# A change to a kernel

A Trainium2 kernel in raw Bass. Each change is traced through the code before it is run; then its result is given, and at the end why.

## The inputs

From the reference program:

~~~python
D_MODEL = 1024
BATCH = 1
SEQ = 256
DEPTH = 2
N_HEADS = 16
N_KV_GROUPS = 2
HEADS_PER_GROUP = N_HEADS // N_KV_GROUPS
HEAD_DIM = 64
N_KV_PARTS = 6
N_BRANCH = 3
L_CMP = 32
STRIDE_CMP = 16
L_SLC = 64
N_SEL = 16
WINDOW = 512
Q_CHUNK = 64
CONV_WIDTH = 31
FFN_HIDDEN = -(-(8 * D_MODEL) // (3 * 256)) * 256
EPS = 1e-6
NEG = -1e30
FORCE = 1e9
DEPTH_2 = 1
N_MEM = 256
D_MIX = D_MODEL
ML_HEADS = 4
ML_DH = D_MIX // 2 // ML_HEADS
ML_W = ML_HEADS * ML_DH
ML_CHUNK = 64
CONV_W = 4
FX_HEADS = 8
FX_DH = (D_MIX - ML_W) // FX_HEADS
FX_W = FX_HEADS * FX_DH
Q_BLOCK = 128
X_HEADS = 4
X_DH = D_MODEL // X_HEADS
D_FF = 4 * D_MODEL
IN_SIZES = (2 * ML_W, ML_W, ML_W, ML_HEADS, ML_HEADS, FX_W, FX_W, FX_W, FX_HEADS)
IN_COLS = 4 * ML_W + 2 * ML_HEADS + 3 * FX_W + FX_HEADS
_drawn_inputs = setup_inputs
def setup_inputs(seed=0):
    out = dict(first_inputs(seed))
    for name, value in second_inputs(seed + 1).items():
        if name != "x":
            out[name + "_2"] = value
    return out
def setup_inputs(seed=0):
    import zlib
    import numpy as np
    out = dict(_drawn_inputs(seed))
    spreads = {}
    factors = {'a_ln_b': 3.12,
     'cmp_pos_k': 8.0,
     'b_norm': 4.921,
     'ml_conv_b_2': 8.0,
     'ml_b_i_2': 64.0,
     'ml_b_f_2': 34.936,
     'fx_b_f_2': 26.168,
     'ln_x_2': 5.077,
     'ln_mem_2': 3.583}
    for name, (base, spread) in spreads.items():
        noise = np.random.default_rng([zlib.crc32(name.encode()), seed]).standard_normal(out[name].shape)
        drawn = base * np.exp(spread * noise) if base else spread * noise
        out[name] = __import__('jax').numpy.asarray(drawn.astype(out[name].dtype))
    for name, factor in factors.items():
        out[name] = (out[name] * factor).astype(out[name].dtype)
    return out
~~~

## The kernel

This version passes the check below. Parts that the changes do not touch are left out, as marked.

~~~python
from contextlib import ExitStack
import concourse.bass as bass
from concourse import mybir
F32 = mybir.dt.float32
F32R = mybir.dt.float32r
ACT = mybir.ActivationFunctionType
ALU = mybir.AluOpType
AX = mybir.AxisListType
P = 128
S, D = 256, 1024
TT = S // P
KT = D // P
# ... lines 13 to 24 left out
RAWS, SPLITS = 4, 3
# ... lines 26 to 33 left out
def build_kernel(nc, a, out):
# ... lines 35 to 40 left out
    with ctx:
        def sb(name, shape, dt=F32):
            return ctx.enter_context(nc.sbuf_tensor(name, shape, dt))
        def halves(name, shape):
            return sb(name + "_hi", shape, F32R), sb(name + "_lo", shape, F32R)
        def sem(name):
            return ctx.enter_context(nc.semaphore(name))
        raw = [sb(f"raw{i}", [P, SLOT]) for i in range(RAWS)]
        split_slot = [halves(f"split{i}", [P, SLOT]) for i in range(SPLITS)]
        h = sb("h", [P, TT, D])
        scaled = sb("scaled", [P, TT, D])
        xn = halves("xn", [P, KT, S])
        ffa = halves("ffa", [P, 4, S])
        act = sb("act", [P, 7184])
        actf = act[:, :]
        PAD = TAPS - 1
        u = sb("u", [P, KT, PAD + S])
        v = sb("v", [P, KT, S])
        vf = v[:, :, :].rearrange("p a b -> p (a b)")
        qT = sb("qT", [P, KT, S])
        qTf = qT[:, :, :].rearrange("p a b -> p (a b)")
        gain_row = sb("gain_row", [P, D])
        gain_ml = sb("gain_ml", [P, MLH * MLD])
        ident = sb("ident", [P, P])
        ones = sb("ones", [P, P])
        mean_w = sb("mean_w", [P, P])
        vecT = sb("vecT", [P, P])
        tapT = sb("tapT", [P, KT, TAPS + TAPS2])
        dist8 = sb("dist8", [P, 3 * P])
        dist8c = sb("dist8c", [P, TT, 16])
        causal = sb("causal", [P, 3 * P])
        causalT = sb("causalT", [P, 3 * P])
        valid = sb("valid", [P, 1])
        nhalf = sb("nhalf", [P, 8])
        eps_col = sb("eps_col", [P, 1])
        posT = sb("posT", [P, 2, 32])
        soft = sb("soft", [P, 3, 800])
        softf = soft[:, :, :].rearrange("p a b -> p (a b)")
        pt = sb("pt", [P, 2, 1024])
        ptf = pt[:, :, :].rearrange("p a b -> p (a b)")
        ssq = sb("ssq", [P, 20])
        msq = sb("msq", [P, 20])
        root_diag = sb("root_diag", [P, TT, P])
        rstd = sb("rstd", [P, 20])
        gates = sb("gates", [P, TT, 48])
        phi2 = sb("phi2", [DH, 2, DH])
        hid = sb("hid", [DH, 2, GROUPS * NCMP])
        kcmp = sb("kcmp", [P, GROUPS, NCMP])
        vcmp = sb("vcmp", [NCMP, GROUPS * DH])
        nmax = sb("nmax", [P, 2, 6])
        rsum = sb("rsum", [P, 2, 6])
        coef = sb("coef", [P, 2, 6])
        rcol = sb("rcol", [P, 2, 8])
        den = dist8[:, 0:48].rearrange("p (r n) -> p r n", n=8)
        expm = dist8[:, 48:64].rearrange("p (t n) -> p t n", t=TT)
        gate_bias = sb("gate_bias", [FXH, 3])
        gtok = dist8[:, 64:96].rearrange("p (t n) -> p t n", t=TT)
        bank = [ctx.enter_context(nc.psum_tensor(f"bank{i}", [P, 512], F32)) for i in range(8)]
        def weights_of(i):
            return pt[:, i % 4, :] if i % 4 < 2 else scaled[:, i % 4 - 2, :]
        def scores_of(i):
            return soft[:, i % 4, :] if i % 4 < 3 else gain_row[:, 0:800]
        vecs = ptf[:, 0:P]
        taps = vf[0:TAPS + TAPS2, 0:D]
        pos = ptf[0:32, 256:512]
        pw2_row = qT[0:1, 0:4, :].rearrange("p a b -> p (a b)")
        QUAD, NQ = 32, P // 32
        ROUNDS, SPAN = 8, S + 28
# ... lines 109 to 114 stand in the diff
        quad_taps = ptf[:, 512:512 + NQ * KT * ROUNDS].rearrange("p (a f j) -> p a f j", a=NQ, f=KT)
        quad_one = ptf[:, 768:768 + QUAD]
        window = ptf[:, 0:2 * 32 * 2 * NCMP].rearrange("p (b l g n) -> p b l g n", b=2, l=32, g=GROUPS)
        BIAS = 416
        biases = actf[:, 0:HEADS * BIAS].rearrange("p (h c) -> p h c", c=BIAS)
        k2 = vf[:, 0:1024].rearrange("p (g b k) -> p g b k", g=GROUPS, b=2)
        vtok = vf[:, 1024:1536].rearrange("p (t b c) -> p t b c", t=TT, b=2)
        memk = actf[:, 0:2048].rearrange("p (f m) -> p f m", m=S)
        memv = actf[:, 2048:4096].rearrange("p (t c) -> p t c", t=TT)
        MLV = MLD + 1
        mlv = actf[:, 4096:4096 + TT * MLH * MLV].rearrange("p (t h c) -> p t h c", t=TT, c=MLV)
        mlo = actf[:, 5136:6160].rearrange("p (t c) -> p t c", t=TT)
        fxv = actf[:, 6160:7184].rearrange("p (t c) -> p t c", t=TT)
        row = scaled[0:FXH, :, :].rearrange("p a b -> p (a b)").rearrange("p (r t) -> p r t", t=S)
        memraw = actf[:, 0:2048].rearrange("p (t n) -> p t n", t=TT)
        uf = u[:, :, :].rearrange("p a b -> p (a b)")
        num = uf[:, 1024:1024 + TT * MLH * MLV].rearrange("p (i c) -> p i c", c=MLV)
        mlsq = uf[:, 0:TT * MLH * MLD].rearrange("p (i c) -> p i c", c=MLD)
        NSA_PIECES = [slice(256, 271), slice(0, 128), slice(128, 256),
                      slice(272, 287), slice(288, 544), slice(544, 800)]
        raw_loaded = [sem(f"raw_loaded{i}") for i in range(RAWS)]
        split_hi = sem("split_hi")
        split_lo = sem("split_lo")
        slots_used = sem("slots_used")
        x_loaded = [sem("x_loaded0"), sem("x_loaded1")]
        vecs_loaded = sem("vecs_loaded")
        taps_loaded = sem("taps_loaded")
        vecs_loaded_pool = sem("vecs_loaded_pool")
        vecs_loaded_sp = sem("vecs_loaded_sp")
        small_loaded = sem("small_loaded")
        mem_loaded = sem("mem_loaded")
        gains_loaded = sem("gains_loaded")
        last_gain_loaded = sem("last_gain_loaded")
        xn_hi = sem("xn_hi")
        ffa_hi = sem("ffa_hi")
        ffa_ready = sem("ffa_ready")
        conv_link = sem("conv_link")
        quad_set = sem("quad_set")
        quad_taps_turned = sem("quad_taps_turned")
# ... lines 154 to 159 stand in the diff
        o_hi = sem("o_hi")
        gates_copied = sem("gates_copied")
        out_stored = sem("out_stored")
        pool_step = sem("pool_step")
        consts_built = sem("consts_built")
        bias_built = sem("bias_built")
        h_ready = sem("h_ready")
        ss_ready = sem("ss_ready")
        ms_ready = sem("ms_ready")
        rstd_ready = sem("rstd_ready")
        root_diag_ready = sem("root_diag_ready")
        turned = sem("turned")
        xn_ready = sem("xn_ready")
        acc_done = sem("acc_done")
        out_ready = sem("out_ready")
        pre_turned = sem("pre_turned")
        pre_copied = sem("pre_copied")
        up_done = sem("up_done")
        gate_act = sem("gate_act")
        glu_done = sem("glu_done")
        conv_out = sem("conv_out")
        stat_done = sem("stat_done")
        centred = sem("centred")
        squared = sem("squared")
        squares_summed = sem("squares_summed")
        halved = sem("halved")
        std_ready = sem("std_ready")
        normed = sem("normed")
        silu_ready = sem("silu_ready")
        pads_zero = sem("pads_zero")
        kv_done = sem("kv_done")
        window_zero = sem("window_zero")
        window_ready = sem("window_ready")
        kv_dve = sem("kv_dve")
        kv_act = sem("kv_act")
        phi_done = sem("phi_done")
        q_done = sem("q_done")
        q_ready = sem("q_ready")
        score_done = sem("score_done")
        shifted = sem("shifted")
        exp_done = sem("exp_done")
        dve_link = sem("dve_link")
        act_link = sem("act_link")
        inverse_ready = sem("inverse_ready")
        coef_ready = sem("coef_ready")
        weighed = sem("weighed")
        p_turned = sem("p_turned")
        pt_dve = sem("pt_dve")
        pt_act = sem("pt_act")
        pv_done = sem("pv_done")
        o_ready = sem("o_ready")
        in2_done = sem("in2_done")
        in2_act = sem("in2_act")
        in2_dve = sem("in2_dve")
        conv4_done = sem("conv4_done")
        qk_ready = sem("qk_ready")
        rows_done = sem("rows_done")
        cols_turned = sem("cols_turned")
        xkv_done = sem("xkv_done")
        xkv_act = sem("xkv_act")
        ml_score = sem("ml_score")
        ml_shift = sem("ml_shift")
        ml_exp = sem("ml_exp")
        ml_weight = sem("ml_weight")
        ml_num = sem("ml_num")
# ... lines 225 to 232 left out
        def chunk(stage, parts, by=None, to_split=True, cols=SLOT):
# ... lines 234 to 238 left out
        def kn(s, n, k=KT):
# ... lines 240 to 242 left out
        def wide(stage, w, start, width, by=None):
            chunk(stage, [(lambda s: kn(s, width), by_rows(w)[:, :, start:start + width])], by,
                  cols=KT * width)
        def pair(stage, w, start, other, by):
            chunk(stage, [(lambda s, b=b: kn(s, 256)[:, :, P * b:P * b + P], by_rows(w)[:, :, c:c + P])
                          for b, c in enumerate((start, other))], by)
# ... lines 249 to 258 left out
        UP0 = {"pw1": 0, "ffn0": KT, "ffn1": KT + FT, "ff": KT + 2 * FT}
        for c in range(KT):
# ... lines 261 to 274 left out
        for b, name in enumerate(("phi_k_w1", "phi_v_w1")):
# ... lines 276 to 293 left out
        chunk("rows", [(lambda s: kn(s, 16)[:, :, 0:8], by_rows(w_in2)[:, :, 2048:2056]),
                       (lambda s: kn(s, 16)[:, :, 8:16], by_rows(w_in2)[:, :, 3592:3600])], (in2_done, 12), cols=KT * 16)
        for c in range(4):
            wide("xkv_k", a["w_xkv_2"][0], 256 * c, 256, (xkv_done, c + 1))
        for c in range(2):
            half_rows("xkv_v", a["w_xkv_2"][0], D + 512 * c, (xkv_done, 4 + 2 * c + 2))
        residual("out2", a["w_out_2"][0], 16)
        for c in range(4):
            wide("xq", a["w_xq_2"][0], 256 * c, 256, (q_done, 5 + c + 1))
        residual("xo", a["w_xo_2"][0], 20)
        for g in range(17):
            if g < 16:
                wide("ff_in", a["w_ff1_2"][0], 256 * g, 256, (up_done, UP0["ff"] + g + 1))
            if g:
                tall("ff_out", a["w_ff2_2"][0], 2 * g - 2, 28, D_FF // P)
        nth = [sum(is_split[:c]) for c in range(len(chunks))]
        of_split = [c for c in range(len(chunks)) if is_split[c]]
        def loads_through(c):
            return 16 * sum(len(chunks[i]) for i in range(c % RAWS, c + 1, RAWS))
        def lo_count(c):
            return split_lo, nth[c] + 1
        def splitter(emit):
            at = [0]
            def through(c):
                while at[0] <= min(c, len(chunks) - 1):
                    if is_split[at[0]]:
                        emit(at[0], nth[at[0]])
                    at[0] += 1
            return through
        stage_before = {FFN0: "pw2", NSA: "ffn0_out", FFN1: "b_out", MID: "ffn1_out", CROSS: "out2",
                        FF: "xo", LAST: "ff_out"}
        def last_before(k):
            return chunk_of[stage_before[k]][-1]
        turning = [CONV, FFN0, NSA, FFN1, IN2, MEM, CROSS, FF]
        gains = {CONV: [("a_norm", 0)], FFN0: [("ffn_norm", 0)], NSA: [("kv_norm", 0), ("b_norm", 0)],
                 FFN1: [("ffn_norm", 8)], IN2: [("ln1_2", 0)], MEM: [("ln_mem_2", 0)],
                 CROSS: [("ln_x_2", 0)], FF: [("ln2_2", 0)]}
        xn_before, n = {}, 0
        for k in turning:
            xn_before[k] = n
            n += 4 * len(gains[k])
        h_order = [FFN0, NSA, FFN1, MID, IN2, CROSS, FF, LAST]
        residuals = [FFN0, NSA, FFN1, MID, CROSS, FF, LAST]
        def h_count(k, t):
            return TT * h_order.index(k) + t + 1
        def ends(k):
            if k in (NSA, MID, LAST):
                return [(t, c) for t in range(TT) for c in range(2)]
            return [(t, c) for c in range(2) for t in range(TT)]
        def tok(t):
            return slice(P * t, P * t + P)
        block = ctx.enter_context(nc.Block())
        vec_loads, tap_loads = [], []
        for name, rows in VECS:
            s = a[name]
            vec_loads.append((vecs[col[name]:col[name] + rows, :],
                              s.rearrange("(k p) -> k p", p=P) if len(s.shape) == 1 else
                              s.rearrange("a (k p) -> (a k) p", p=P)))
        tap_loads.append((taps[0:TAPS, :], a["a_dw_w"][0]))
        tap_loads.append((taps[TAPS:TAPS + TAPS2, :], a["ml_conv_w_2"][0]))
        for b, name in enumerate(("cmp_pos_k", "cmp_pos_v")):
            for g in range(2):
                tap_loads.append((pos[:, P * b + DH * g:P * b + DH * g + DH], a[name]))
        pool_loads, act_loads, sp_loads = vec_loads[0:3], vec_loads[3:9], vec_loads[9:]
        @block.sync
        def _(sp):
# ... lines 360 to 387 stand in the diff
                    for dst, src in sp_loads:
                        sp.dma_start(dst, src).then_inc(vecs_loaded_sp, 16)
                    for dst, src in tap_loads:
                        sp.dma_start(dst, src).then_inc(taps_loaded, 16)
            for t in range(TT):
                sp.wait_ge(out_ready, t + 1)
                sp.dma_start(out[0].rearrange("(t p) n -> p t n", p=P)[:, t, :],
                             scaled[:, t, :]).then_inc(out_stored, 16)
            sp.wait_ge(out_stored, 32)
        @block.gpsimd
        def _(pool):
            nc.gpsimd.memset(ident[:, :], 0.0).then_inc(pool_step, 1)
            nc.gpsimd.memset(nhalf[:, :], -0.5).then_inc(pool_step, 1)
            nc.gpsimd.memset(eps_col[:, :], EPS).then_inc(pool_step, 1)
            pool.wait_ge(pool_step, 3)
            nc.gpsimd.affine_select(out=ident[:, :], in_=ident[:, :], compare_op=ALU.not_equal, fill=1.0,
                                    base=0, pattern=[[-1, P]], channel_multiplier=1).then_inc(consts_built, 1)
            for dst, src in pool_loads:
                pool.dma_start(dst, src).then_inc(vecs_loaded_pool, 16)
            def root(k):
                for t in range(TT):
                    c = TT * k + t
                    pool.wait_ge(ss_ready, c + 1)
                    nc.gpsimd.tensor_scalar(msq[:, c:c + 1], ssq[:, c:c + 1], EPS, None,
                                            ALU.add).then_inc(ms_ready, 1)
                    pool.wait_ge(ms_ready, c + 1)
                    nc.gpsimd.tensor_tensor(rstd[:, c:c + 1], msq[:, c:c + 1], nhalf[:, 0:1],
                                            ALU.pow).then_inc(rstd_ready, 1)
            root(CONV)
            nc.gpsimd.memset(mean_w[:, :], 1.0 / D).then_inc(pool_step, 1)
            nc.gpsimd.memset(causal[:, :], 0.0).then_inc(pool_step, 1)
            nc.gpsimd.memset(causalT[:, :], 0.0).then_inc(pool_step, 1)
            nc.gpsimd.memset(valid[:, :], 1.0).then_inc(pool_step, 1)
            nc.gpsimd.memset(ones[:, :], 1.0).then_inc(pool_step, 1)
            nc.gpsimd.iota(dist8[:, 0:P], pattern=[[8, P]], base=0, channel_multiplier=-8,
                           allow_small_or_imprecise_dtypes=True).then_inc(pool_step, 1)
            nc.gpsimd.iota(dist8[:, P:3 * P], pattern=[[8, 2 * P]], base=-8 * P, channel_multiplier=-8,
                           allow_small_or_imprecise_dtypes=True).then_inc(pool_step, 1)
            nc.gpsimd.iota(dist8c[:, :, :], pattern=[[-8 * P, 2], [128, 16]], base=8 * 31,
                           channel_multiplier=-8, allow_small_or_imprecise_dtypes=True).then_inc(pool_step, 1)
            pool.wait_ge(pool_step, 11)
            def mask(m, pattern, base, step):
                nc.gpsimd.affine_select(out=m, in_=m, compare_op=ALU.is_ge, fill=NEG, base=base,
                                        pattern=pattern, channel_multiplier=step).then_inc(consts_built, 1)
            for m in (dist8, causal):
                mask(m[:, 0:P], [[-1, P]], 0, 1)
                mask(m[:, P:3 * P], [[-1, 2 * P]], P, 1)
            mask(dist8c[:, :, :], [[P, 2], [-16, 16]], -31, 1)
            mask(causalT[:, 0:2 * P], [[1, 2 * P]], 0, -1)
            mask(causalT[:, 2 * P:3 * P], [[1, P]], 0, -1)
            nc.gpsimd.affine_select(out=valid[:, :], in_=valid[:, :], compare_op=ALU.is_ge, fill=0.0,
                                    base=-31, pattern=[[0, 1]], channel_multiplier=1).then_inc(consts_built, 1)
            root(FFN0)
            pool.wait_ge(h_ready, h_count(FFN0, 1))
            pool.wait_ge(consts_built, 9)
            for i in range(HEADS):
                slope = 2.0 ** (-8.0 * (i + 1) / HEADS)
                nc.gpsimd.tensor_scalar(biases[:, i, 0:3 * P], dist8[:, :], slope, None, ALU.mult)
                nc.gpsimd.tensor_scalar(biases[:, i, 3 * P:3 * P + 32],
                                        dist8c[:, :, :].rearrange("p a b -> p (a b)"), slope, None,
                                        ALU.mult).then_inc(bias_built, 1)
            pool.wait_ge(h_ready, h_count(NSA, 0))
            nc.gpsimd.memset(ptf[:, 0:2 * 32 * 2 * NCMP], 0.0).then_inc(window_zero, 1)
            for k in (NSA, FFN1, MID, IN2, MEM):
                root(k)
            pool.wait_ge(ml_sq, 1)
            nc.gpsimd.tensor_scalar(den[:, 4, :], den[:, 3, :], 1.0 / MLD, EPS, ALU.mult,
                                    ALU.add).then_inc(ml_ms, 1)
            pool.wait_ge(ml_ms, 1)
            nc.gpsimd.tensor_tensor(den[:, 5, :], den[:, 4, :], nhalf[:, :], ALU.pow).then_inc(ml_rstd, 1)
            for k in (CROSS, FF, LAST):
                root(k)
        @block.scalar
        def _(sc):
            for dst, src in act_loads:
                sc.dma_start(dst, src).then_inc(vecs_loaded, 16)
            def split(c, m):
                sc.wait_ge(raw_loaded[c % RAWS], loads_through(c))
                if m >= SPLITS:
                    sc.wait_ge(*freed[of_split[m - SPLITS]])
                n = used_cols[c]
                nc.scalar.activation(split_slot[m % SPLITS][0][:, 0:n], raw[c % RAWS][:, 0:n],
                                     ACT.Copy).then_inc(split_hi, 1)
            through = splitter(split)
            def squares(k, src, ready, together=False):
                idx = turning.index(k) if k in turning else None
                def diagonal(t):
                    if idx:
                        sc.wait_ge(turned, 4 * idx)
                    sc.wait_ge(rstd_ready, TT * k + t + 1)
                    nc.scalar.activation(root_diag[:, t, :], ident[:, :], ACT.Copy,
                                         scale=rstd[:, TT * k + t:TT * k + t + 1]).then_inc(root_diag_ready, 1)
                for t in range(TT):
                    ready(t)
                    nc.scalar.activation(scaled[:, t, :], src[:, t, :], ACT.Square, scale=D ** -0.5,
                                         accum_out=ssq[:, TT * k + t:TT * k + t + 1]).then_inc(ss_ready, 1)
                    if idx is not None and not together:
                        diagonal(t)
                for t in range(TT if together else 0):
                    diagonal(t)
            def h_squares(k):
                if k in stage_before:
                    through(last_before(k) + 2)
                squares(k, h, lambda t: sc.wait_ge(h_ready, h_count(k, t)))
            def take_hi(k, which=0):
                name, off = gains[k][which]
                for n in range(4):
                    if which == 0:
                        sc.wait_ge(turned, 4 * turning.index(k) + n + 1)
                    for kt in (2 * n, 2 * n + 1):
                        g = col[name] + off + kt
                        x = nc.scalar.activation(xn[0][:, kt, :], bank[n][:, S * (kt % 2):S * (kt % 2) + S], ACT.Copy,
                                                 scale=vecT[:, g:g + 1])
                    x.then_inc(xn_hi, 1)
                if k in stage_before and which == 0:
                    through(last_before(k) + 3)
            sc.wait_ge(consts_built, 1)
            squares(CONV, h, lambda t: sc.wait_ge(x_loaded[t], 16), together=True)
# ... lines 506 to 511 stand in the diff
                if ft >= 4:
                    sc.wait_ge(glu_done, ft - 3)
# ... lines 514 to 519 stand in the diff
            sc.dma_start(pw2_row, a["a_pw2_b"]).then_inc(small_loaded, 16)
            sc.wait_ge(pads_zero, 1)
            for b, (name, m) in enumerate((("fx_b_f_2", FXH), ("ml_b_f_2", MLH), ("ml_b_i_2", MLH))):
                sc.dma_start(gate_bias[0:m, b:b + 1], a[name].rearrange("a n -> n a")).then_inc(small_loaded, 16)
            sc.dma_start(gain_ml[:, :], a["ml_norm_2"].broadcast_to([P, MLH * MLD])).then_inc(gains_loaded, 16)
            for n, ft in enumerate(CONV_PE):
                sc.wait_ge(quad_done, n + 1)
                nc.scalar.activation(v[:, ft, :], bank[4 + n % 4][:, 0:S], ACT.Identity,
                                     bias=vecT[:, col["a_dw_b"] + ft:col["a_dw_b"] + ft + 1]
                                     ).then_inc(conv_out, 1)
            for j in range(2):
                sc.wait_ge(centred, j + 1)
                nc.scalar.activation(actf[:, D * j:D * j + D], vf[:, D * j:D * j + D],
                                     ACT.Square).then_inc(squared, 1)
            sc.wait_ge(stat_done, 2)
            nc.scalar.activation(softf[:, 0:S], bank[1][:, 0:S], ACT.Sqrt, bias=eps_col[:, :]).then_inc(std_ready, 1)
            for ft in range(KT):
                sc.wait_ge(normed, ft // 2 + 1)
                nc.scalar.activation(v[:, ft, :], v[:, ft, :], ACT.Silu,
                                     bias=vecT[:, col["a_ln_b"] + ft:col["a_ln_b"] + ft + 1],
                                     scale=vecT[:, col["a_ln_g"] + ft:col["a_ln_g"] + ft + 1]
                                     ).then_inc(silu_ready, 1)
            def ffn_act(which):
                stage = f"ffn{which}"
                for ft in range(FT):
                    through(chunk_of[stage + "_in"][ft] + 2)
                    n, b = UP0[stage] + ft, slice(S * (ft % 4), S * (ft % 4) + S)
                    sc.wait_ge(up_done, n + 1)
                    nc.scalar.activation(softf[:, b], bank[ft % 4][:, 0:S], ACT.Silu).then_inc(gate_act, 1)
                    sc.wait_ge(glu_done, n + 1)
                    if ft >= 4:
                        sc.wait_ge(*freed[chunk_of[stage + "_out"][ft // 2 - 2]])
                    nc.scalar.activation(ffa[0][:, ft % 4, :], ptf[:, b], ACT.Copy).then_inc(ffa_hi, 1)
            h_squares(FFN0)
            take_hi(FFN0)
            ffn_act(0)
            h_squares(NSA)
            take_hi(NSA)
            def nsa_exp(i):
                s = scores_of(i)
                sc.wait_ge(shifted, i + 1)
                for n, piece in enumerate(NSA_PIECES):
                    x = nc.scalar.activation(s[:, piece], s[:, piece], ACT.Exp, scale=-1.0,
                                             bias=nmax[:, i % 2, n:n + 1], accum_out=rsum[:, i % 2, n:n + 1])
                x.then_inc(exp_done, 1)
            sc.wait_ge(kv_done, 3)
            take_hi(NSA, 1)
            through(chunk_of["q"][0])
            for half in range(2):
                nc.scalar.activation(k2[DH * half:DH * half + DH, 1, :, :].rearrange("p b k -> p (b k)"),
                                     bank[5][DH:P, :], ACT.Copy).then_inc(kv_act, 1)
            through(chunk_of["q"][1])
            sc.wait_ge(phi_done, 2)
            nc.scalar.activation(hid[:, :, :].rearrange("p b n -> p (b n)"), bank[7][0:DH, 0:4 * NCMP],
                                 ACT.Silu).then_inc(kv_act, 1)
            sc.wait_ge(q_done, 1)
            nc.scalar.activation(gates[:, :, :].rearrange("p t c -> p (t c)"), bank[4][:, 0:96],
                                 ACT.Sigmoid).then_inc(q_ready, 1)
            for b in range(4):
                through(min(chunk_of["q"][b] + 2, chunk_of["q"][3] + 1))
                if b == 3:
                    nsa_exp(0)
                sc.wait_ge(q_done, b + 2)
                nc.scalar.activation(qTf[:, 512 * b:512 * b + 512], bank[Q_BANK[b]][:, :],
                                     ACT.Copy).then_inc(q_ready, 1)
# ... lines 585 to 625 left out
            for b in range(4):
                through(chunk_of["ml_qk"][b] + 2)
                sc.wait_ge(in2_done, b + 1)
                nc.scalar.activation(u[:, 2 * b:2 * b + 2, PAD:PAD + S],
# ... lines 630 to 632 left out
            for ft in range(KT):
# ... lines 634 to 743 left out
            for g in range(D_FF // S):
# ... lines 745 to 749 left out
                sc.wait_ge(glu_done, n + 1)
# ... lines 751 to 756 left out
        def _(ve):
# ... lines 758 to 764 left out
            def split(c, m):
                ve.wait_ge(split_hi, m + 1)
                n, (hi, lo) = used_cols[c], split_slot[m % SPLITS]
                less_hi(lo[:, 0:n], raw[c % RAWS][:, 0:n], hi[:, 0:n]).then_inc(split_lo, 1)
# ... lines 769 to 780 left out
            def add(k):
                last = last_before(k)
                through(last + 1)
                for n, (t, c) in enumerate(ends(k)):
                    if t and c == (0 if k in (NSA, MID, LAST) else 1):
                        through(last + 2)
                    ve.wait_ge(acc_done, 4 * residuals.index(k) + n + 1)
# ... lines 788 to 792 left out
            nc.vector.memset(u[:, :, 0:PAD], 0.0).then_inc(pads_zero, 1)
            for r in range(RING):
                nc.vector.memset(quad_u[P - QUAD:P, r, :, SPAN - 1:SPAN], 0.0).then_inc(quad_set, 1)
# ... lines 796 to 800 left out
            def glu_pw1(ft):
# ... lines 802 to 804 left out
                nc.vector.scalar_tensor_tensor(
                    out=u[:, ft, PAD:PAD + S], in0=bank[ft % 4][:, 0:S], scalar=vecT[:, b:b + 1],
                    in1=softf[:, S * (ft % 4):S * (ft % 4) + S], op0=ALU.add, op1=ALU.mult).then_inc(glu_done, 1)
            glu_pw1(0)
            ve.wait_ge(pre_turned, 2)
            nc.vector.tensor_copy(tapT[:, :, :].rearrange("p k c -> p (k c)"),
                                  bank[5][:, 0:KT * (TAPS + TAPS2)]).then_inc(pre_copied, 1)
# ... lines 812 to 815 left out
            for g in range(NQ):
                q = slice(QUAD * g, QUAD * g + QUAD)
# ... lines 818 to 820 left out
            link(nc.vector.tensor_copy(quad_taps[:, :, :, :].rearrange("p a f j -> p (a f j)"),
                                       bank[7][:, 0:NQ * KT * ROUNDS]))
            link(nc.vector.memset(quad_taps[P - QUAD:P, :, :, ROUNDS - 1:ROUNDS], 0.0))
            def quad_weights(n):
                if n >= RING:
                    ve.wait_ge(quad_done, n - RING + 1)
                shape = [P, NQ, ROUNDS, QUAD]
                nc.vector.tensor_tensor(quad_w[:, n % RING, :, :, :],
                                        quad_taps[:, :, CONV_PE[n], :].unsqueeze(3).broadcast_to(shape),
# ... lines 830 to 832 left out
            for ft in range(2, KT):
                tasks.append(lambda ft=ft: glu_pw1(ft))
                if ft - 2 < len(CONV_PE):
                    tasks.append(lambda n=ft - 2: quad_weights(n))
            tasks += [lambda j=j: through(chunk_of["pw2"][j]) for j in range(3)]
            ve.wait_ge(glu_done, 2)
            taps_done, tap_done = 0, {}
            for j in range(TAPS):
# ... lines 841 to 844 left out
                for ft in CONV_DVE:
                    tap, dst, src = tapT[:, ft, j:j + 1], v[:, ft, :], u[:, ft, j:j + S]
                    b = col["a_dw_b"] + ft
                    if j == 0:
                        ve.wait_ge(glu_done, ft + 1)
# ... lines 850 to 899 left out
            def glu(which):
                stage = f"ffn{which}"
                for ft in range(FT):
# ... lines 903 to 905 left out
                    nc.vector.tensor_tensor(ptf[:, b], bank[ft % 4][:, S:2 * S], softf[:, b],
                                            ALU.mult).then_inc(glu_done, 1)
# ... lines 908 to 938 left out
            def nsa_shift(i):
# ... lines 940 to 943 left out
                for n, piece in enumerate(NSA_PIECES):
# ... lines 945 to 963 left out
            def nsa_weigh(i):
                ve.wait_ge(coef_ready, i + 1)
                for n, piece in enumerate(NSA_PIECES):
# ... lines 967 to 1012 left out
            for group in range(2):
                through(chunk_of["ml_qk"][2 * group + 1] + 2)
                ve.wait_ge(in2_act, 2 * group + 2)
                for j in range(TAPS2):
                    for f in range(4):
                        ft = 4 * group + f
                        src = u[:, ft, PAD - TAPS2 + 1 + j:PAD - TAPS2 + 1 + j + S]
# ... lines 1020 to 1132 left out
            def row_weigh(n, i, pieces, buffer):
                ve.wait_ge(exp_done, n + 1)
                link(nc.vector.reciprocal(coef[:, i % 2, 0:2], rsum[:, i % 2, 0:2]))
                for t, piece in enumerate(pieces):
# ... lines 1137 to 1195 left out
            for g in range(D_FF // S):
# ... lines 1197 to 1199 left out
                nc.vector.scalar_tensor_tensor(out=ptf[:, b], in0=bank[g % 4][:, :], scalar=0.0,
                                               in1=softf[:, 512 * (g % 3):512 * (g % 3) + 512],
                                               op0=ALU.max, op1=ALU.mult).then_inc(glu_done, 1)
# ... lines 1203 to 1214 left out
        def _(te):
            mm = nc.tensor.matmul
            turn_of = [0]
            def weights(stage, n, k, unsplit=False):
# ... lines 1219 to 1221 left out
                if not is_split[c]:
                    te.wait_ge(raw_loaded[c % RAWS], loads_through(c))
                    return c, raw[c % RAWS]
# ... lines 1225 to 1232 left out
            def part(pair, *index):
                return [x[index] for x in pair]
            ALL = slice(None)
            def turn(k, src=h):
                idx = turning.index(k)
                for t in range(TT):
                    te.wait_ge(root_diag_ready, TT * idx + t + 1)
                    for kt in range(KT):
# ... lines 1241 to 1244 left out
            def features(dst, w, c0, ready=None):
                for kt in range(KT):
                    if ready is not None and kt % 2 == 0:
                        te.wait_ge(xn_ready, ready + kt // 2 + 1)
                    x = mm3(dst, part(w, ALL, kt, slice(c0, c0 + P)), part(xn, ALL, kt, ALL),
                            kt == 0, kt == KT - 1)
                return x
            def tokens(dst, w, cols, t, k0=0, k1=KT, first=True, ready=None, left=None):
                for kt in range(k0, k1):
                    if ready:
                        te.wait_ge(*ready(kt))
                    x = mm3(dst, part(left, ALL, kt - k0, tok(t)) if left else part(xn, ALL, kt, tok(t)),
                            part(w, ALL, kt - k0, cols),
                            kt == 0 and first, kt == KT - 1)
                return x
            def feature_pair(stage, n, b, before=None, ready=None):
                c, w = weights(stage, n, KT)
# ... lines 1262 to 1265 left out
                used(c, x)
            def by_token(stage, n, b0, b1, each=None):
                for half in range(2):
                    c, w = weights(stage, n + half, 4)
                    for t, b in enumerate((b0, b1)):
                        x = tokens(bank[b][:, :], w, ALL, t, 4 * half, 4 * half + 4)
                        if half and each:
                            x.then_inc(each, 1)
                    if not (half and each):
                        used(c, x)
            def residual_product(stage, bias=False, ready=None, free=None, heads_in=None):
                for col_half in range(2):
                    for half in range(2):
                        c, w = weights(stage, 2 * col_half + half, 4)
                        for t in range(TT):
                            dst = bank[4 + 2 * t + col_half][:, :]
                            if t and free and col_half == half == 0:
                                te.wait_ge(*free)
                            if bias and half == 0:
                                mm(dst, ones[0:1, :], pw2_row[0:1, 512 * col_half:512 * col_half + 512],
                                   start=True, stop=False)
                            x = tokens(dst, w, ALL, t, 4 * half, 4 * half + 4, first=not bias,
                                       ready=ready if col_half == 0 and t == 0 else None,
                                       left=heads_in if half else None)
                            if half:
                                x.then_inc(acc_done, 1)
                        if half == 0:
                            used(c, x)
            def down(stage, g, count, ready):
                c, w = weights(stage, g, 2)
                te.wait_ge(ffa_ready, ready)
                for t in range(TT):
                    for half in range(2):
                        for q in range(2):
                            kt = 2 * g + q
                            x = mm3(bank[4 + 2 * t + half][:, :], part(ffa, ALL, kt % 4, tok(t)),
                                    part(w, ALL, q, slice(512 * half, 512 * half + 512)),
                                    kt == 0, kt == count - 1)
                        if kt == count - 1:
                            x.then_inc(acc_done, 1)
                if 2 * g + 2 < count:
                    used(c, x)
            te.wait_ge(consts_built, 1)
            te.wait_ge(vecs_loaded, 16 * len(act_loads))
            te.wait_ge(vecs_loaded_pool, 16 * len(pool_loads))
            te.wait_ge(vecs_loaded_sp, 16 * len(sp_loads))
            nc.tensor.transpose(bank[4][:, 0:P], vecs, ident[:, :]).then_inc(pre_turned, 1)
            turn(CONV)
            def turn_taps():
                te.wait_ge(taps_loaded, 16 * len(tap_loads))
                m = TAPS + TAPS2
                for k in range(KT):
                    x = nc.tensor.transpose(bank[5][:, m * k:m * k + m], taps[:, P * k:P * k + P], ident[0:m, 0:m])
                x.then_inc(pre_turned, 1)
                for b in range(2):
                    x = nc.tensor.transpose(bank[6][:, 32 * b:32 * b + 32], pos[:, P * b:P * b + P], ident[0:32, 0:32])
                x.then_inc(pre_turned, 1)
            def turn_quads():
                te.wait_ge(pre_copied, 2)
                for q in range(NQ):
                    for g in range(NQ):
                        x = mm(bank[7][QUAD * g:QUAD * g + QUAD, KT * ROUNDS * q:KT * ROUNDS * q + KT * ROUNDS],
                               ident[:, QUAD * q:QUAD * q + QUAD], tapT[:, :, g:g + 4 * ROUNDS:4],
                               start=True, stop=True)
                x.then_inc(quad_taps_turned, 1)
# ... lines 1331 to 1337 stand in the diff
                    for q in range(NQ):
                        x = mm(bank[4 + n % 4][QUAD * q:QUAD * q + QUAD, 0:S], quad_w[:, slot, q, j, :],
                               quad_u[:, slot, q, 4 * j:4 * j + S], start=j == 0, stop=j == ROUNDS - 1)
                x.then_inc(quad_done, 1)
            for ft in range(KT):
                feature_pair("pw1", ft, ft % 4, (glu_done, ft - 3) if ft >= 4 else None,
                             xn_before[CONV] if ft == 0 else None)
                if ft == 0:
                    turn_taps()
                if ft == 1:
                    turn_quads()
                if 4 <= ft < KT - 1:
                    conv(ft - 4)
            for n in range(3, len(CONV_PE)):
                conv(n)
            def mean(ft, dst, src, stage):
                x = mm(dst, mean_w[:, :], src, start=ft == 0, stop=ft == KT - 1)
                if ft == KT - 1:
                    x.then_inc(stat_done, 1)
            te.wait_ge(pads_zero, 2)
            te.wait_ge(consts_built, 9)
            te.wait_ge(glu_done, KT)
            order = sorted(range(KT), key=lambda ft: (CONV_PE + CONV_DVE).index(ft))
            for n, ft in enumerate(order):
                if ft in CONV_PE:
                    te.wait_ge(conv_out, CONV_PE.index(ft) + 1)
                else:
                    te.wait_ge(conv_dve, CONV_DVE.index(ft) + 1)
                x = mm(bank[0][:, 0:S], mean_w[:, :], v[:, ft, :], start=n == 0, stop=n == KT - 1)
            x.then_inc(stat_done, 1)
            te.wait_ge(squares_summed, 1)
            mm(bank[1][:, 0:S], mean_w[:, :], actf[:, 0:S], start=True, stop=True).then_inc(stat_done, 1)
            te.wait_ge(small_loaded, 16 * 6)
            residual_product("pw2", bias=True, ready=lambda kt: (silu_lo, kt // 2 + 1))
            def ffn(k, which):
                stage = f"ffn{which}"
                turn(k)
                for g in range(FC + 1):
                    if g < FC:
                        for ft in (2 * g, 2 * g + 1):
                            feature_pair(stage + "_in", ft, ft % 4,
                                         (glu_done, UP0[stage] + ft - 3) if ft >= 4 else None,
                                         xn_before[k] if ft == 0 else None)
                    if g:
                        down(stage + "_out", g - 1, FT, FT * which + 2 * g)
            ffn(FFN0, 0)
            turn(NSA)
            feature_pair("kv", 0, 4, ready=xn_before[NSA])
            feature_pair("kv", 1, 5)
            c, w = weights("kv", 2, KT)
            for t in range(TT):
                x = tokens(bank[6][:, S * t:S * t + S], w, ALL, t)
            used(c, x)
            te.wait_ge(window_ready, 8)
            for b in range(2):
                c, w = weights("phi", b, 1)
                w = w[:, :].rearrange("p (l e) -> p l e", e=DH)
                for l in range(32):
                    x = mm(bank[7][0:DH, 2 * NCMP * b:2 * NCMP * b + 2 * NCMP], w[:, l, :],
                           window[:, b, l, :, :].rearrange("p g n -> p (g n)"), start=l == 0, stop=l == 31)
                used(c, x)
            lanes = [slice(0, DH), slice(DH, P)]
            def nsa_score(p):
                if p:
                    te.wait_ge(shifted, 2 * p)
# ... lines 1403 to 1413 left out
            c, w = weights("gates", 0, KT)
# ... lines 1415 to 1488 left out
            c, w = weights("rows", 0, KT)
# ... lines 1490 to 1502 left out
            for b, r in enumerate((1, 2)):
# ... lines 1504 to 1525 left out
            te.wait_ge(qk_ready, KT)
# ... lines 1527 to 1644 left out
            for g in range(D_FF // S + 1):
                if g < D_FF // S:
                    feature_pair("ff_in", g, g % 4, (glu_done, UP0["ff"] + g - 3) if g >= 4 else None,
# ... lines 1648 to 1655 left out
def kernel(**inputs):
# ... lines 1657 to 1661 left out
    for name in _INS:
        arrays[f"in_{name}"] = np.ascontiguousarray(inputs[name])
        aps[name] = nc.dram_tensor(f"in_{name}", arrays[f"in_{name}"].shape, F32, kind="ExternalInput").ap()
    out = nc.dram_tensor("out", (1, S, D), F32, kind="ExternalOutput").ap()
# ... lines 1666 to 1668 left out
~~~

## The check

Each version is built for the chip and then run in the instruction-level simulator with its race detector on. The run must end, and the outputs must be finite and agree with the reference within bounds. A version can fail by a data race, a semaphore race, a deadlock, NaN or inf, wrong values, a read of memory that it has not written, or a refusal by the build. The simulator fills memory that was never written with NaN and refuses most reads of bytes that still belong to an earlier tile. The race detector takes semaphore waits and drains, with what follows from them, as order. Queue order serves between TensorE's matmuls and transposes, except in the row-tile case below; on another engine it does not order a compute instruction's write after an earlier compute instruction's read, whatever the distance. It also counts as data races, when nothing orders them, two engines on one PSUM bank and 32-partition quadrant, reads included; two matmuls from different row tiles of one tiling mode into one bank and quadrant; and two Pool instructions in which different Q7 cores both read or both write the same 16 partitions, the cores being counted from each operand's start partition. A wait on an engine's compute instruction covers its earlier compute instructions. Most reads of SBUF or PSUM bytes last written under another tensor's name are refused, padding included.

## Change 1, to the kernel above

~~~diff
--- before.py
+++ after.py
@@ -109,6 +109,7 @@
         CONV_DVE = [0, 1]
         CONV_PE = [2, 3, 4, 5, 6, 7]
         RING = 3
+        u_rows = nc.dram_tensor("u_rows", (KT, P, PAD + S), F32, kind="Internal").ap()
         quad_u = actf[:, 0:RING * NQ * SPAN].rearrange("p (r a x) -> p r a x", a=NQ, x=SPAN)
         at = RING * NQ * SPAN
         quad_w = actf[:, at:at + RING * NQ * ROUNDS * QUAD].rearrange("p (r a j c) -> p r a j c", a=NQ, j=ROUNDS, c=QUAD)
@@ -154,6 +155,7 @@
         quad_built = sem("quad_built")
         quad_loaded = [sem(f"quad_loaded{i}") for i in range(RING)]
         quad_done = sem("quad_done")
+        u_stored = sem("u_stored")
         conv_dve = sem("conv_dve")
         silu_hi = sem("silu_hi")
         silu_lo = sem("silu_lo")
@@ -360,28 +362,29 @@
             for t in range(TT):
                 sp.dma_start(h[:, t, :], a["x"][0].rearrange("(t p) n -> p t n", p=P)[:, t, :]
                              ).then_inc(x_loaded[t], 16)
-            def shift_copies(n):
-                ft, slot = CONV_PE[n], n % RING
-                sp.wait_ge(glu_done, ft + 1)
+            def shifted_copies(ft):
+                n = CONV_PE.index(ft)
+                slot = n % RING
+                sp.wait_ge(u_stored, 16 * (n + 1))
                 if n == 0:
                     sp.wait_ge(quad_set, RING)
                 if n >= RING:
                     sp.wait_ge(quad_done, n - RING + 1)
                 for g in range(NQ):
                     w = SPAN - (g == NQ - 1)
-                    for q in range(NQ):
-                        sp.dma_start(quad_u[QUAD * g:QUAD * g + QUAD, slot, q, 0:w],
-                                     u[QUAD * q:QUAD * q + QUAD, ft, g:g + w]).then_inc(quad_loaded[slot], 16)
-            conv_at = {ft + RAWS + 1: n for n, ft in enumerate(CONV_PE)}
+                    sp.dma_start(quad_u[QUAD * g:QUAD * g + QUAD, slot, :, 0:w],
+                                 u_rows[ft].rearrange("(a c) x -> c a x", c=QUAD)[:, :, g:g + w]
+                                 ).then_inc(quad_loaded[slot], 16)
+            conv_at = {8: [2], 9: [3], 10: [4], 11: [5], 12: [6, 7]}
             for c, parts in enumerate(chunks):
+                for ft in conv_at.get(c, []):
+                    shifted_copies(ft)
                 if c >= RAWS:
                     last = c - RAWS
                     if is_split[last]:
                         sp.wait_ge(*lo_count(last))
                     else:
                         sp.wait_ge(*freed[last])
-                if c in conv_at:
-                    shift_copies(conv_at[c])
                 for place, src in parts:
                     sp.dma_start(place(raw[c % RAWS]), src).then_inc(raw_loaded[c % RAWS], 16)
                 if c == 0:
@@ -506,6 +509,9 @@
             through(0)
             sc.wait_ge(pre_copied, 1)
             take_hi(CONV)
+            def store_row(ft):
+                sc.wait_ge(glu_done, ft + 1)
+                sc.dma_start(u_rows[ft], u[:, ft, :]).then_inc(u_stored, 16)
             for ft in range(KT):
                 through(chunk_of["pw1"][ft] + 2)
                 sc.wait_ge(up_done, ft + 1)
@@ -514,6 +520,9 @@
                 nc.scalar.activation(softf[:, S * (ft % 4):S * (ft % 4) + S], bank[ft % 4][:, S:2 * S], ACT.Sigmoid,
                                      bias=vecT[:, col["a_pw1_b"] + 8 + ft:col["a_pw1_b"] + 9 + ft]
                                      ).then_inc(gate_act, 1)
+                if ft - 1 in CONV_PE:
+                    store_row(ft - 1)
+            store_row(KT - 1)
             through(chunk_of["pw2"][2])
             for b, name in enumerate(("phi_k_w2", "phi_v_w2")):
                 sc.dma_start(phi2[:, b, :], a[name]).then_inc(small_loaded, 16)
@@ -1331,7 +1340,7 @@
             def conv(n):
                 slot = n % RING
                 te.wait_ge(quad_built, n + 1)
-                te.wait_ge(quad_loaded[slot], 16 * NQ * NQ * (n // RING + 1))
+                te.wait_ge(quad_loaded[slot], 16 * NQ * (n // RING + 1))
                 if n >= 4:
                     te.wait_ge(conv_out, n - 3)
                 for j in range(ROUNDS):
~~~

### Trace

1. The diff, in order.
   - A DRAM tensor `u_rows` (8, 128, 286), internal, is added.
   - A semaphore `u_stored` is added.
   - SP: `shift_copies` becomes `shifted_copies(ft)`. It waits on `u_stored` instead of `glu_done`. Four DMAs per row now read `u_rows` into `quad_u`, where there were sixteen reading `u`.
   - SP: `conv_at` is now {8:[2], 9:[3], 10:[4], 11:[5], 12:[6,7]}, and the copies come before the raw slot wait.
   - ACT: `store_row(ft)` is defined. It waits `glu_done >= ft+1` and stores `u[:, ft, :]` to `u_rows[ft]`, with +16 on `u_stored`.
   - ACT: row ft-1 is stored after each sigmoid when ft-1 is in `CONV_PE`, and row 7 after the loop.
   - TensorE: the `quad_loaded` wait becomes `16 * NQ * (n // RING + 1)`.

2. Shapes. PAD is TAPS-1 = 30 and S = 256, so a row has 286 columns; SPAN = 284. For g = 0, 1, 2, w = 284 and the reads end at 284, 285 and 286. For g = 3, w = 283 and the read ends at 286. None leaves the row. The source view `"(a c) x -> c a x"` with c = 32 is [32, 4, w]. The destination `quad_u[32g:32g+32, slot, :, 0:w]` is [32, 4, w], with partitions in dim 0 and later dims inside the row, as the Trainium skill's SBUF page requires. Element (c, a, x) is u[32a+c, ft, g+x], the value that the old copy for q = a placed there. The last dim is contiguous and both sides are F32. The view is legal.

3. Who writes the bytes of `u_rows`? Each of rows 2 to 7 is stored whole, all 286 columns. Rows 0 and 1 are neither stored nor read. The source pads come from `memset(u[:, :, 0:PAD], 0.0)` on DVE, before every `glu_pw1`. The wait `glu_done >= ft+1` covers earlier DVE instructions, so pads and body are both in place for the store. The last column of quadrant 3 in `quad_u` is still set by the memset behind `quad_set`, and n = 0 still waits `quad_set >= 3`.

4. The `quad_loaded` counts. Each round on a slot adds 4·16 = 64. TensorE waits 64 for n = 0, 1, 2 and 128 for n = 3, 4, 5. A slot's second round is issued only after `quad_done >= n-2`, and conv(n-3) has by then waited for the first 64. So the two rounds never overlap in flight. This count closes.

5. Could the new SP positions deadlock?
   - At c = 8, SP needs store 2, which ACT issues in ft = 3 after `through(5)`. Chunk 5 is already loaded.
   - At c = 9 it needs store 3 (ft = 4, `through(6)`), and at c = 10 store 4 (ft = 5, `through(7)`).
   - At c = 11 it needs store 5 (ft = 6, `through(8)`). Chunk 8 has been issued by then. It also needs `quad_done >= 1`, from conv(0) after pw1 pair 4.
   - At c = 12 it needs store 6 (ft = 7, `through(9)`), then store 7 after the loop with `glu_done >= 8`, along with `quad_done >= 2` and `>= 3`.
   - DVE's `quad_weights(5)` follows `glu_pw1(7)` in the task list, so store 7 does not wait on it. `quad_weights(3)` and `(4)` need only conv(0) and conv(1), whose copies sit at c = 8 and 9.

   The printed waits show no cycle. The bodies of `glu_pw1` and the task pacing are left out.

6. The `u_stored` counts. SP waits `sp.wait_ge(u_stored, 16 * (n + 1))`, that is 16, 32, 48, 64, 80, 96. The increments come from separate DMAs issued by ACT: store 2 in ft = 3, store 3 in ft = 4, store 4 in ft = 5, store 5 in ft = 6, store 6 in ft = 7 and store 7 last. Can store 3 be in flight while SP waits for 16 on behalf of store 2?

7. What ACT does between stores 2 and 3: `through(6)`, `up_done >= 5`, the line `if ft >= 4: sc.wait_ge(glu_done, ft - 3)`, the sigmoid, and `glu_done >= 4`. ACT itself does not wait on `u_stored`. `up_done` for ft = 4 needs chunk 4, banks and `xn`, none of which follows SP's c = 8 position. Chunk 6 is loaded at c = 6. `glu_done >= 4` is DVE's `glu_pw1(3)`, whose printed inputs are bank, vector and sigmoid data. Nothing printed makes store 3 wait for store 2 to complete.

8. Does a later place supply the order? Store 4 is issued in ft = 5 after `through(7)`, and chunk 7 comes before SP's first `u_stored` wait. The first ACT step that depends on that wait is `through(8)` in ft = 6, because chunk 8's load follows `shifted_copies(2)` on SP. So stores 2, 3 and 4 may all be outstanding when SP looks for 16. The pattern continues later: when SP waits 32 or 48, the next store can already have been issued.

9. Does the shared ACT queue order the completions? The Trainium skill's DMA page states that HWDGE completion is not FIFO per issuing engine. It adds that two DMAs in flight on one semaphore can satisfy a threshold with increments of the later one, and it asks for one semaphore per in-flight slot. Here `u_stored >= 16` can be reached by a mix of stores 2 and 3, for instance 12 engines of one and 4 of the other. The wait for row 2 can therefore be met by different increments. If it passes early, the four SP reads of `u_rows[2]` race the store's DRAM write.

10. The other shared DMA semaphores among the printed lines do not have this form. `vecs_loaded`, `taps_loaded`, `small_loaded` and `out_stored` are waited at their full totals, and `x_loaded` has one semaphore per tile. `raw_loaded` is split by slot, with reuse behind the slot's release. The final `u_stored >= 96` is a full total and sound; the five thresholds below it are not.

11. Space and reuse. `u_rows` is DRAM and takes no SBUF. `u` is rewritten by the later ACT activations of the `ml_qk` stage, far behind SP's wait for 96 and the convolution that depends on it. That reuse is not the problem.

12. Weighing. Shapes, pads, `quad_loaded` and the printed wait graph hold. The fault is the partial wait on `u_stored` with several unordered stores outstanding, and it is met first at SP's c = 8 wait for 16. A possible data race on `u_rows` follows from the same gap and ranks behind it, since the ambiguous wait precedes the read. The forecast is a semaphore race; the remaining doubt is whether the detector treats one queue's stores as ordered.

Verdict before the run: it fails with a semaphore race (chance of passing: 14 in 100).

### Result

The version failed with a semaphore race.

~~~text
SemaphoreRace: Activation (I-700) increments semaphore 128:u_stored from 16 to 32 and is not ordered after SP (I-86)'s wait for it >= 16, which can be met by Activation (I-692) (incremented it to 16) and also by this update: on hardware the wait may pass after either.
~~~

## Trying a fix

Steps 6 to 9 found this fault. SP (I-86) waits `u_stored` >= 16 for row 2; Activation I-692 raises it to 16 and I-700, likely row 3's store, to 32. The repair must give each of the six stores its own count.

~~~diff
--- before.py
+++ after.py
@@ -156,5 +156,5 @@
         quad_loaded = [sem(f"quad_loaded{i}") for i in range(RING)]
         quad_done = sem("quad_done")
-        u_stored = sem("u_stored")
+        u_stored = [sem(f"u_stored{i}") for i in range(len(CONV_PE))]
         conv_dve = sem("conv_dve")
         silu_hi = sem("silu_hi")
@@ -366,5 +366,5 @@
                 n = CONV_PE.index(ft)
                 slot = n % RING
-                sp.wait_ge(u_stored, 16 * (n + 1))
+                sp.wait_ge(u_stored[n], 16)
                 if n == 0:
                     sp.wait_ge(quad_set, RING)
@@ -512,5 +512,5 @@
             def store_row(ft):
                 sc.wait_ge(glu_done, ft + 1)
-                sc.dma_start(u_rows[ft], u[:, ft, :]).then_inc(u_stored, 16)
+                sc.dma_start(u_rows[ft], u[:, ft, :]).then_inc(u_stored[CONV_PE.index(ft)], 16)
             for ft in range(KT):
                 through(chunk_of["pw1"][ft] + 2)
~~~

Each row's semaphore receives one store's 16 and is waited once at that full total, so no later store can meet the wait. Issue order and the wait graph stay as traced. Five semaphores are added: the message numbers `u_stored` 128 and roughly 76 follow, so about 210 of 256 are reached. A race or deadlock in left-out lines that this fault hid is the remaining risk, and a small one. Chance of passing: 88 in 100.

The patched version passed the check.

The run confirms that the patch cures the fault in the simulator: each wait now takes one store's full count. It was not run on a chip. It gives up five more semaphores, no overlap and no part of the change. "The repair must give each of the six stores its own count" is too strong: an ACT wait in `store_row` for the earlier stores would also do, without their overlap. "About 210 of 256" guesses at left-out lines.

## Why change 1 failed

The deciding rule is the message's: an update that could also meet a wait must be ordered after it. Being ordered after the increments that the wait counted would serve as well, and nothing printed makes ACT wait for a store to land before it issues the next one. Before the change no store stood in between: SP copied from `u` itself after `sp.wait_ge(glu_done, ft + 1)`, a count that DVE's own instructions raise.

A chip could be harmed too. By the Trainium skill's DMA page, SP could read part of a `u_rows` row before it lands, feeding stale values to the convolution. Not run on a chip.

The trace in hindsight. The forecast was right. Step 6 raised the deciding question, step 7 showed that nothing printed holds store 3 until store 2 completes, and step 9 applied the completion rule. The recount agrees: thresholds 16 to 96, store 2 in the ft = 3 trip, store 3 in ft = 4, and 64 per round on `quad_loaded`. Step 8 is false about store 4: TensorE runs pair 5 after `conv(0)`, which waits on `quad_loaded` for the copies of row 2, so `sc.wait_ge(up_done, ft + 1)` in ft = 5, not `through(8)` in ft = 6, is the first ACT step that depends on SP's wait for 16. Store 4 is therefore ordered after that wait, and only store 3 can be outstanding beside store 2 there, which is the update that step 7 found. Steps 5 and 8 rest partly on left-out lines for the chunk numbering, for which chunks are split, and for DVE's pacing; step 11 rests on the left-out later stages. The message settles the doubt left in step 12 for this wait: the detector does not take the increments of these two stores as ordered by their one queue. The pass of the patched version shows that the new SP positions do not deadlock in the simulator. The data race ranked second comes from the same wait, and the patched version does not have it.

To carry over. When a change puts several DMAs on one semaphore and waits for less than the full count, check that each DMA that a wait does not count is issued only after that wait has passed or the counted DMAs have landed; otherwise its increments can meet that wait, even from the same queue.
